# A change to a kernel

A Trainium2 kernel in raw Bass for eight cores. Each change is traced through the code before it is run; then its result is given, and at the end why.

## The inputs

From the reference program:

~~~python
D_MODEL = 1024
BATCH = 8
SEQ = 2048
DEPTH = 2
DEC_BATCH = 128
DEC_SEQ = 1
PAST_LEN = 16384
PAGE_SIZE = 128
N_MIXERS = 2
N_POOL_LAYERS = (DEPTH + N_MIXERS - 1) // N_MIXERS
N_CONV_LAYERS = DEPTH // N_MIXERS
POOL_WINDOWS = (2, 4, 8, 16)
N_POOL_GROUPS = len(POOL_WINDOWS)
POOL_GROUP = D_MODEL // N_POOL_GROUPS
POOL_STATE = max(POOL_WINDOWS) - 1
CONV_WIDTH = 3
CONV_STATE = CONV_WIDTH - 1
D_CONV = D_MODEL
D_FF = 4 * D_MODEL
N_MEM = 256
MEM_HEADS = 4
MEM_HEAD_DIM = D_MODEL // MEM_HEADS
EPS = 1e-6
kernel_name = "hybrid_pool_shortconv_memxattn_step"
def setup_inputs(seed: int = 0) -> dict:
    key = jax.random.key(seed)
    ks = jax.random.split(key, 24)
    f32 = jnp.float32
    nrm = lambda k, shape, s: jax.random.normal(k, shape, f32) * s
    gain = lambda k, shape: 1.0 + 0.05 * jax.random.normal(k, shape, f32)
    mem_shape = (DEPTH, DEC_BATCH, N_MEM, MEM_HEADS, MEM_HEAD_DIM)
    return {
        "x_prompt": nrm(ks[0], (BATCH, SEQ, D_MODEL), 1.0),
        "x_sample": nrm(ks[1], (DEC_BATCH, DEC_SEQ, D_MODEL), 1.0),
        "state_pool": nrm(ks[2], (N_POOL_LAYERS, DEC_BATCH, POOL_STATE, D_MODEL), 1.0),
        "state_conv": nrm(ks[3], (N_CONV_LAYERS, DEC_BATCH, CONV_STATE, D_CONV), 1.0),
        "cache_mem_k": nrm(ks[4], mem_shape, 1.0),
        "cache_mem_v": nrm(ks[5], mem_shape, 1.0),
        "mem_prompt": nrm(ks[6], (BATCH, N_MEM, D_MODEL), 1.0),
        "g_mix": gain(ks[7], (DEPTH, D_MODEL)),
        "g_attn": gain(ks[8], (DEPTH, D_MODEL)),
        "g_mem": gain(ks[9], (DEPTH, D_MODEL)),
        "g_ffn": gain(ks[10], (DEPTH, D_MODEL)),
        "g_final": gain(ks[11], (D_MODEL,)),
        "w_pool": nrm(ks[12], (N_POOL_LAYERS, N_POOL_GROUPS, POOL_GROUP, POOL_GROUP), POOL_GROUP ** -0.5),
        "pool_scale": 0.5 + 0.1 * jax.random.normal(ks[13], (N_POOL_LAYERS, D_MODEL), f32),
        "w_conv_in": nrm(ks[14], (N_CONV_LAYERS, D_MODEL, 3 * D_CONV), D_MODEL ** -0.5),
        "w_conv": nrm(ks[15], (N_CONV_LAYERS, CONV_WIDTH, D_CONV), CONV_WIDTH ** -0.5),
        "w_conv_out": nrm(ks[16], (N_CONV_LAYERS, D_CONV, D_MODEL), D_CONV ** -0.5),
        "w_q": nrm(ks[17], (DEPTH, D_MODEL, D_MODEL), D_MODEL ** -0.5),
        "w_kv": nrm(ks[18], (DEPTH, D_MODEL, 2 * D_MODEL), D_MODEL ** -0.5),
        "w_o": nrm(ks[19], (DEPTH, D_MODEL, D_MODEL), D_MODEL ** -0.5),
        "w_up": nrm(ks[20], (DEPTH, D_MODEL, D_FF), D_MODEL ** -0.5),
        "w_down": nrm(ks[21], (DEPTH, D_FF, D_MODEL), D_FF ** -0.5),
    }
~~~

## The kernel

This version passes the check below. Parts that the changes do not touch are left out, as marked.

~~~python
import contextlib
from bisect import bisect_right
import numpy as np
import concourse.bass as bass
import concourse.mybir as mybir
from concourse.bass_utils import run_bass_kernel_spmd
F32 = mybir.dt.float32
BF16 = mybir.dt.bfloat16
AF = mybir.ActivationFunctionType
ALU = mybir.AluOpType
AX = mybir.AxisListType
PE, ACT, DVE, POOL, SP = "pe", "act", "dve", "pool", "sp"
NCORES = 8
D = 1024
NCH = 8
SEQ = 2048
NS = 16
NTOK = SEQ + NS
# ... lines 19 to 24 stand in the diff
TW = 416
R_MIX, R_ATTN, R_MEM, R_FFN, R_FINAL, R_PSCALE, R_WCONV = 0, 2, 4, 6, 8, 9, 10
NGV = 13
NBC = 1536 + 4 * 48
POOL_WINDOWS = (2, 4, 8, 16)
class V:
    __slots__ = ("ap", "ivs", "excl")
    def __init__(self, ap, ivs, excl=False):
        self.ap, self.ivs, self.excl = ap, ivs, excl
class Op:
    __slots__ = ("eng", "kind", "fn", "chan", "idx", "sig", "val", "cwaits", "dwaits")
class Seg:
    __slots__ = ("w", "rc", "rd")
    def __init__(self):
        self.w, self.rc, self.rd = None, {}, []
    def copy(self):
        s = Seg()
        s.w, s.rc, s.rd = self.w, dict(self.rc), list(self.rd)
# ... lines 43 to 69 left out
class Prog:
# ... lines 71 to 74 left out
        self.last = {}
    def add(self, eng, kind, fn, reads, writes, chan=None, after=()):
        op = Op()
        op.eng, op.kind, op.fn, op.chan = eng, kind, fn, chan
# ... lines 79 to 101 left out
        op.dwaits = list(dw.items())
# ... lines 103 to 105 left out
        self.last[eng] = op
# ... lines 107 to 112 left out
def build_program():
    nc = bass.Bass("TRN2", target_bir_lowering=False)
    P = Prog()
    def din(name, shape):
        return nc.dram_tensor(name, list(shape), F32, kind="ExternalInput").ap()
    def dout(name, shape):
        return nc.dram_tensor(name, list(shape), F32, kind="ExternalOutput").ap()
    x_d = din("x", [SEQ, D])
    xs_d = din("xs", [NS, D])
    spool_d = din("spool", [NS * 15, D])
    sconv_d = din("sconv", [NS * 2, D])
    ck_d = din("ck", [2, NS, NMEM, D])
    cv_d = din("cv", [2, NS, NMEM, D])
    mem_d = din("mem", [NMEM, D])
    gv_d = din("gv", [NGV, D])
    ident_d = din("ident", [128, 128])
    bands_d = din("bands", [128, NBC])
    wpool_d = din("w_pool", [4, 256, 256])
    wcin_d = din("w_conv_in", [D, 3 * D])
    wcout_d = din("w_conv_out", [D, D])
    wq_d = din("w_q", [2, D, D])
    wkv_d = din("w_kv", [2, D, 2 * D])
    wo_d = din("w_o", [2, D, D])
    wup_d = din("w_up", [2, D, 4 * D])
    wdn_d = din("w_down", [2, 4 * D, D])
    y_d = dout("y", [SEQ, D])
    ys_d = dout("ys", [NS, D])
    npp_d = dout("npp", [15, D])
    ncp_d = dout("ncp", [2, D])
    mk_d = dout("mk", [2, NMEM, D])
# ... lines 143 to 148 stand in the diff
    def DV(ap):
        return V(ap, [])
    class T:
        def __init__(self, off, dt, shape):
            assert off % 4 == 0
            self.off, self.dt, self.shape = off, dt, tuple(shape)
            self.esz = 4 if dt == F32 else 2
            n = _prod(shape)
            self.nbytes = n * self.esz
            assert off + self.nbytes <= MEM_BYTES, (off, self.nbytes)
            base = MEM[:, off // 2: (off + self.nbytes) // 2]
            if dt == F32:
                base = base.bitcast(F32)
            if len(shape) == 2:
                base = base.rearrange("p (a b) -> p a b", a=shape[0])
            elif len(shape) == 3:
                base = base.rearrange("p (a b c) -> p a b c", a=shape[0], b=shape[1])
# ... lines 166 to 171 left out
        def __call__(self, *idx, p=None):
# ... lines 173 to 187 left out
            ivs = []
# ... lines 189 to 199 left out
    def sl(a, b):
        return slice(a, b)
    def PSv(bank, a, b, m=128):
        return V(PS[0:m, bank, a:b], [(PSB + bank * 2048, PSB + (bank + 1) * 2048)], excl=True)
    def PSr(bank, pat, m=128, **kw):
        return V(PS[0:m, bank, :].rearrange(pat, **kw), [(PSB + bank * 2048, PSB + (bank + 1) * 2048)], excl=True)
    bank_ctr = [0]
    bank_mod = [7]
    def nxt():
        b = bank_ctr[0] % bank_mod[0]
        bank_ctr[0] += 1
        return b
    top = [0]
    def palloc(dt, shape):
        t = T(top[0], dt, shape)
        top[0] += (t.nbytes + 63) // 64 * 64
        return t
    X = palloc(F32, [NCH, NTOK])
    U3 = palloc(BF16, [NCH, NTOK])
    WS = [palloc(BF16, [NCH, D]) for _ in range(3)]
    IDF = palloc(F32, [128])
    ONESB = palloc(BF16, [128])
# ... lines 222 to 232 stand in the diff
        def __init__(self):
            self.top = SCR0
        def alloc(self, dt, shape):
            t = T(self.top, dt, shape)
            self.top += (t.nbytes + 63) // 64 * 64
            assert self.top <= MEM_BYTES, ("scratch overflow", self.top - SCR0, SCR_BYTES)
            return t
    def mm(out, lhsT, rhs, start, stop):
        P.add(PE, "c", lambda e, o=out.ap, l=lhsT.ap, r=rhs.ap: e.matmul(out=o, lhsT=l, rhs=r, start=start, stop=stop),
              [lhsT, rhs], [out])
    def mmx(out, lhsT, rhs, start, stop, is_transpose=False):
        P.add(PE, "c", lambda e, o=out.ap, l=lhsT.ap, r=rhs.ap: e.matmul(out=o, lhsT=l, rhs=r, start=start, stop=stop,
                                                                   is_transpose=is_transpose, skip_group_check=True),
              [lhsT, rhs], [out])
    def tp(out, in_, ident):
        P.add(PE, "c", lambda e, o=out.ap, i=in_.ap, d=ident.ap: e.transpose(out=o, in_=i, identity=d), [in_, ident], [out])
    def act(out, in_, func, scale=1.0, bias=0.0):
        rd = [in_]
        sc = scale
        if isinstance(scale, V):
            rd.append(scale)
            sc = scale.ap
        P.add(ACT, "c", lambda e, o=out.ap, i=in_.ap: e.activation(out=o, in_=i, func=func, bias=bias, scale=sc), rd, [out])
    def stt(out, in0, scalar, in1, op0, op1, eng=DVE):
        rd = [in0, in1]
        sc = scalar
        if isinstance(scalar, V):
            rd.append(scalar)
            sc = scalar.ap
        P.add(eng, "c", lambda e, o=out.ap, a=in0.ap, b=in1.ap: e.scalar_tensor_tensor(out=o, in0=a, scalar=sc, in1=b, op0=op0, op1=op1),
              rd, [out])
    def tt(out, in0, in1, op, eng=DVE):
        P.add(eng, "c", lambda e, o=out.ap, a=in0.ap, b=in1.ap: e.tensor_tensor(out=o, in0=a, in1=b, op=op), [in0, in1], [out])
    def tsc(out, in0, s1, op0, eng=DVE):
        rd = [in0]
        sc = s1
        if isinstance(s1, V):
            rd.append(s1)
            sc = s1.ap
        P.add(eng, "c", lambda e, o=out.ap, a=in0.ap: e.tensor_scalar(out=o, in0=a, scalar1=sc, scalar2=None, op0=op0), rd, [out])
    def cp(out, in_, eng=DVE):
        if eng == ACT:
            P.add(ACT, "c", lambda e, o=out.ap, i=in_.ap: e.copy(out=o, in_=i), [in_], [out])
        else:
# ... lines 277 to 282 stand in the diff
        P.add(q, "d", lambda e, o=out.ap, i=in_.ap: e.dma_start(out=o, in_=i), [in_], [out], chan=chan, after=after)
    evac_ctr = [0]
    def evac_eng():
        evac_ctr[0] += 1
        return ACT if evac_ctr[0] % 2 else DVE
    def wsrc_sq(ap2d):
        return ap2d.rearrange("(kc p) e -> p kc e", p=128)
    wlist = []
    for l in range(2):
        wlist.append((f"wk{l}", wsrc_sq(wkv_d[l][:, 0:D])))
# ... lines 293 to 298 left out
        wlist.append((f"wq{l}", wsrc_sq(wq_d[l])))
        wlist.append((f"wo{l}", wsrc_sq(wo_d[l])))
        for qq in range(4):
            wlist.append((f"up{l}_{qq}", wsrc_sq(wup_d[l][:, qq * D:(qq + 1) * D])))
            wlist.append((f"dn{l}_{qq}", wsrc_sq(wdn_d[l][qq * D:(qq + 1) * D, :])))
    widx = {n: i for i, (n, _) in enumerate(wlist)}
    wloaded = [0]
    def wload_next():
# ... lines 307 to 310 left out
        dma(POOL, WS[i % 3](), DV(wlist[i][1]), f"w{i % 3}")
    def W(name):
        i = widx[name]
        assert i < wloaded[0], name
        return WS[i % 3]
    def wrelease(name):
        i = widx[name]
        while wloaded[0] <= i + 3 and wloaded[0] < len(wlist):
            wload_next()
# ... lines 320 to 330 stand in the diff
            tp(PSv(bk, c * 16, c * 16 + NGV), GV2(sl(c * 128, (c + 1) * 128), p=(0, NGV)), V(IDF.ap[0:NGV, 0:NGV], IDF().ivs))
        cp(G(sl(0, NCH), sl(0, NGV)), V(PS[:, bk, 0:128].rearrange("p (c r) -> p c r", c=NCH)[:, :, 0:NGV], PSv(bk, 0, 1).ivs, True))
    def mixer0_phase():
        bank_mod[0] = 8
        s2 = Scratch()
        s2.top = sc.top
        XS3 = [XS[0], XS[1], GVS, s2.alloc(F32, [D])]
        NXS = 4
        SQJ = s2.alloc(F32, [D])
        UTM = [s2.alloc(BF16, [D]) for _ in range(3)]
        GBC = s2.alloc(F32, [D])
        PLB = [s2.alloc(BF16, [NCH, 128]) for _ in range(2)]
        BANDS = s2.alloc(BF16, [NBC])
        WP = s2.alloc(BF16, [2, 4, 256])
        UF = s2.alloc(F32, [D])
        UCF = s2.alloc(F32, [D])
        WPF = T(UF.off, F32, [2, 4, 256])
# ... lines 348 to 363 left out
        dma(SP, GV2(p=(0, NGV)), DV(gv_d), "c")
        for cc in range(2):
            dma(SP, WPF(cc), DV(wpool_d[:, cc * 128:(cc + 1) * 128, :].rearrange("g p e -> p g e")), "c2")
        for cc in range(2):
# ... lines 368 to 370 left out
        def stA(tb):
            xs = XS3[tb % NXS]
            if tb >= 2:
                dma(SP, xs(), DV(x_d[tb * 128:(tb + 1) * 128, :]), f"xs{tb % NXS}")
            act(SQJ(), xs(), AF.Square)
            red(stat(tb, 0), SQJ())
            act(stat(tb, 1), stat(tb, 0), AF.Ln, scale=1.0 / D, bias=EPS)
            act(stat(tb, 2), stat(tb, 1), AF.Exp, scale=-0.5)
            stt(UTM[tb % 3](), xs(), stat(tb, 2), GBC(), ALU.mult, ALU.mult)
            if tb == 15:
                stt(UF(), xs(), stat(tb, 2), GBC(), ALU.mult, ALU.mult)
                dma(SP, DV(npp_d), UF(p=(113, 128)), "uf")
        def stB(tb):
            bks = [nxt(), nxt()]
            utm = UTM[tb % 3]
            for c in range(NCH):
                wi = c // 2
                out = PSv(bks[c // 4], (c % 4) * 128, (c % 4 + 1) * 128)
                if tb == 0:
                    mm(out, utm(sl(c * 128, (c + 1) * 128)), band(wi, 2), True, True)
                else:
                    mm(out, UTM[(tb - 1) % 3](sl(c * 128, (c + 1) * 128)), band(wi, 1), True, False)
                    mm(out, utm(sl(c * 128, (c + 1) * 128)), band(wi, 0), False, True)
            for half in range(2):
                cp(PLB[tb % 2](sl(half * 4, half * 4 + 4)), PSr(bks[half], "p (j t) -> p j t", j=4), eng=ACT)
        def stC(tb):
            bks = [nxt(), nxt()]
# ... lines 398 to 402 left out
            for g in range(4):
                for j in range(2):
                    ec = 2 * g + j
# ... lines 406 to 412 left out
        def wpiece():
            if not pieces:
                return
            wi_, kc = pieces.pop(0)
# ... lines 417 to 437 left out
        dma(SP, xs(p=(0, NS)), DV(xs_d), "xs2")
        bk = nxt()
# ... lines 440 to 444 left out
        red(STAT(0, sl(0, 1), p=P16), SQJ(p=P16))
        act(STAT(0, sl(1, 2), p=P16), STAT(0, sl(0, 1), p=P16), AF.Ln, scale=1.0 / D, bias=EPS)
        act(STAT(0, sl(2, 3), p=P16), STAT(0, sl(1, 2), p=P16), AF.Exp, scale=-0.5)
        stt(UCF(p=P16), xs(p=P16), STAT(0, sl(2, 3), p=P16), GBC(p=P16), ALU.mult, ALU.mult)
        cp(UCB(p=P16), UCF(p=P16), eng=ACT)
        dma(SP, DV(nps_d[:, 14, :]), UCF(p=P16), "ucf")
        bk = nxt()
# ... lines 452 to 459 left out
        bk = nxt()
        for g in range(4):
            for j in range(2):
                ec = 2 * g + j
# ... lines 464 to 467 left out
    def norm_a(c0, n, SQ):
        act(SQ(sl(0, NCH), sl(0, n)), X(sl(0, NCH), sl(c0, c0 + n)), AF.Square)
    def norm_b(c0, n, grow, outv, SQ, RSTD, extra=None):
        bk = nxt()
        for c in range(NCH):
            mm(PSv(bk, 0, n), ONESB(), SQ(c, sl(0, n)), c == 0, c == NCH - 1)
        act(PSv(bk, 0, n), PSv(bk, 0, n), AF.Ln, scale=1.0 / D, bias=EPS)
        act(RSTD(sl(0, n)), PSv(bk, 0, n), AF.Exp, scale=-0.5)
        for c in range(NCH):
            stt(outv(c), X(c, sl(c0, c0 + n)), G(c, sl(grow, grow + 1)), RSTD(sl(0, n)), ALU.mult, ALU.mult)
        if extra is not None:
            extra(RSTD)
    def norm(c0, n, grow, outv, SQ, RSTD, extra=None):
        norm_a(c0, n, SQ)
        norm_b(c0, n, grow, outv, SQ, RSTD, extra)
    def kv_phase(l, KT, VV):
        bank_mod[0] = 8
# ... lines 485 to 491 left out
        for nb in range(2):
# ... lines 493 to 501 left out
        bk = nxt()
        for c in range(NCH):
            mm(PSv(bk, 0, NMEM), ONESB(), SQM(c), c == 0, c == NCH - 1)
        act(PSv(bk, 0, NMEM), PSv(bk, 0, NMEM), AF.Ln, scale=1.0 / D, bias=EPS)
        act(RSM(), PSv(bk, 0, NMEM), AF.Exp, scale=-0.5)
# ... lines 507 to 510 left out
        for ep in range(4):
            bk = nxt()
            for j in range(2):
                ec = ep * 2 + j
# ... lines 515 to 519 left out
        for which, Wt, od in ((0, Wk, mk_d), (1, Wv, mv_d)):
            for nb in range(2):
                st = ST[si % 3]
                for half in range(2):
                    bk = nxt()
                    for kc in range(NCH):
                        mm(PSv(bk, 0, 512), MEMN(kc, sl(nb * 128, (nb + 1) * 128)), Wt(kc, sl(half * 512, (half + 1) * 512)),
                           kc == 0, kc == NCH - 1)
                    cp(st(sl(half * 512, (half + 1) * 512)), PSv(bk, 0, 512), eng=ACT)
                    if which == 1:
                        cp(VV(nb, sl(half * 512, (half + 1) * 512)), st(sl(half * 512, (half + 1) * 512)), eng=DVE)
                    yield
                dma(SP, DV(od[l, nb * 128:(nb + 1) * 128, :]), st(), f"st{si % 3}")
                si += 1
        wrelease(f"wk{l}")
        wrelease(f"wv{l}")
    kv_scr_top = [SCR0]
    KT = palloc(BF16, [NCH, NMEM])
    VV = palloc(BF16, [2, D])
    SCRB = top[0]
    class Scratch2(Scratch):
# ... lines 541 to 649 stand in the diff
        SQ = s2.alloc(BF16, [NCH, TW])
        RSTD = [s2.alloc(F32, [TW]) for _ in range(2)]
        UT = [s2.alloc(BF16, [NCH, TW]) for _ in range(2)]
        GC = [s2.alloc(F32, [TW]) for _ in range(2)]
        ACC = [s2.alloc(F32, [TW]) for _ in range(2)]
        CH = [s2.alloc(F32, [2 + TW]) for _ in range(2)]
        SCT = s2.alloc(F32, [NCH, NS, 2])
        NCt = s2.alloc(F32, [NCH, 2])
        CHS = s2.alloc(F32, [NCH, NS])
        STG = [s2.alloc(F32, [D]) for _ in range(2)]
        Wb, Wc, Wh = W("cin_b"), W("cin_c"), W("cin_h")
        dma(SP, STG[0](p=(0, 32)), DV(sconv_d), "stg0")
        bk = nxt()
        for c in range(NCH):
            tp(PSv(bk, c * 32, (c + 1) * 32), STG[0](sl(c * 128, (c + 1) * 128), p=(0, 32)), V(IDF.ap[0:32, 0:32], IDF().ivs))
        cp(SCT(), V(PS[:, bk, 0:256].rearrange("p (c b j) -> p c b j", c=NCH, b=NS), PSv(bk, 0, 1).ivs, True))
        dma(SP, DV(ncs_d[:, 0, :]), DV(sconv_d.rearrange("(b j) d -> b j d", j=2)[:, 1, :]), "d2d")
        def nA(ti):
            c0, n, npmt, ns = TILES[ti]
            norm_a(c0, n, SQ)
        def nB(ti):
            c0, n, npmt, ns = TILES[ti]
            norm_b(c0, n, R_MIX + 1, lambda c, n=n, ti=ti: UT[ti % 2](c, sl(0, n)), SQ, RSTD[ti % 2])
        def stB(ti, mid=None):
            c0, n, npmt, ns = TILES[ti]
            last = ti == NT - 1
            ut = UT[ti % 2]
# ... lines 677 to 705 left out
        for ti in range(NT):
# ... lines 707 to 712 left out
        bks = [nxt(), nxt()]
        for c in range(NCH):
            tp(PSv(bks[c // 4], (c % 4) * 128, (c % 4 + 1) * 128, m=2), NCt(c), IDF())
        for hf in range(2):
            cp(STG[0](sl(hf * 512, (hf + 1) * 512), p=(0, 2)), PSv(bks[hf], 0, 512, m=2), eng=evac_eng())
        dma(SP, DV(ncp_d), STG[0](p=(0, 2)), "stg0")
        bks = [nxt(), nxt()]
        for c in range(NCH):
            tp(PSv(bks[c // 4], (c % 4) * 128, (c % 4 + 1) * 128, m=NS), CHS(c), IDF())
        for hf in range(2):
            cp(STG[1](sl(hf * 512, (hf + 1) * 512), p=(0, NS)), PSv(bks[hf], 0, 512, m=NS), eng=evac_eng())
        dma(SP, DV(ncs_d[:, 1, :]), STG[1](p=(0, NS)), "stg1")
        Wco = W("cout")
        for ti in range(NT):
            c0, n, npmt, ns = TILES[ti]
            for ec in range(NCH):
                bk = nxt()
                for kc in range(NCH):
# ... lines 731 to 921 stand in the diff
            for fc in range(NCH):
                bk = nxt()
                for kc in range(NCH):
                    mm(PSv(bk, 0, n), Wu(kc, sl(fc * 128, (fc + 1) * 128)), U3(kc, sl(c0, c0 + n)), kc == 0, kc == NCH - 1)
                r = R[rc[0] % 4]
                rc[0] += 1
                act(r(sl(0, n)), PSv(bk, 0, n), AF.Relu)
                if fin and q == 3:
# ... lines 930 to 938 stand in the diff
            for ec in range(NCH):
                bk = nxt()
# ... lines 941 to 948 stand in the diff
            if ns:
                blocks.append((npmt, n, True))
            for a, b, is_s in blocks:
                m = b - a
                bks = [nxt(), nxt()]
                for c in range(NCH):
                    tp(PSv(bks[c // 4], (c % 4) * 128, (c % 4 + 1) * 128, m=m), X(c, sl(c0 + a, c0 + b)), IDF())
                k = stg_ctr[0] % 2
                stg_ctr[0] += 1
                st = STG[k]
                for hf in range(2):
                    act(SQT(sl(hf * 512, (hf + 1) * 512), p=(0, m)), PSv(bks[hf], 0, 512, m=m), AF.Square)
                red(SSs(sl(0, 1), p=(0, m)), SQT(p=(0, m)))
                act(SSs(sl(1, 2), p=(0, m)), SSs(sl(0, 1), p=(0, m)), AF.Ln, scale=1.0 / D, bias=EPS)
                act(SSs(sl(2, 3), p=(0, m)), SSs(sl(1, 2), p=(0, m)), AF.Exp, scale=-0.5)
                for hf in range(2):
                    stt(st(sl(hf * 512, (hf + 1) * 512), p=(0, m)), PSv(bks[hf], 0, 512, m=m), SSs(sl(2, 3), p=(0, m)),
                        GB(sl(hf * 512, (hf + 1) * 512), p=(0, m)), ALU.mult, ALU.mult)
                if is_s:
                    dma(SP, DV(ys_d), st(p=(0, m)), f"stg{k}")
# ... lines 969 to 1003 stand in the diff
        cnt = 0
        for op in P.q[e]:
            if op.kind == "c" and op.sig:
                cnt += 1
            op.val = cnt
    def emit(name, e):
        known = {}
        for op in P.q[name]:
            for d in op.cwaits:
# ... lines 1013 to 1030 left out
    with nc.Block() as block:
        @block.tensor
        def _(e):
            emit(PE, e)
        @block.scalar
        def _(e):
            emit(ACT, e)
        @block.vector
        def _(e):
            emit(DVE, e)
        @block.gpsimd
        def _(e):
            emit(POOL, e)
        @block.sync
        def _(e):
# ... lines 1046 to 1111 left out
~~~

## The check

Each version is built for the chip and then run in the instruction-level simulator with its race detector on. The run must end, and the outputs must be finite and agree with the reference within bounds. A version can fail by a data race, a semaphore race, a deadlock, NaN or inf, wrong values, a read of memory that it has not written, or a refusal by the build. The simulator fills memory that was never written with NaN and refuses most reads of bytes that still belong to an earlier tile.

## Change 1, to the kernel above

~~~diff
--- before.py
+++ after.py
@@ -19,6 +19,9 @@
 NMEM = 256
 EPS = 1e-6
 PSB = 1 << 24
+QDB = 1 << 28
+PZM = 66
+PZW = 64 + PZM
 MEM_BYTES = 212480
 TILES = [(0, 416, 416, 0), (416, 416, 416, 0), (832, 416, 416, 0), (1248, 416, 416, 0), (1664, 400, 384, 16)]
 NT = len(TILES)
@@ -143,6 +146,7 @@
     mv_d = dout("mv", [2, NMEM, D])
     nps_d = dout("nps", [NS, 15, D])
     ncs_d = dout("ncs", [NS, 2, D])
+    qd_d = nc.dram_tensor("qd", [2, NS, D], BF16, kind="Internal").ap()
     es = contextlib.ExitStack()
     MEM = es.enter_context(nc.sbuf_tensor("MEM", [128, MEM_BYTES // 2], BF16))
     PS = es.enter_context(nc.psum_tensor("PS", [128, 8, 512], F32))
@@ -222,11 +226,10 @@
     G = palloc(F32, [NCH, 16])
     INV = palloc(F32, [16])
     HALO = palloc(F32, [NCH, 2])
-    PB = palloc(BF16, [NS, 2, 4])
-    SS = palloc(F32, [NS, 2, 4])
-    QS = palloc(BF16, [D])
-    RDS = palloc(F32, [NS, 4])
-    OTS = palloc(BF16, [NCH, NS])
+    PBC = palloc(BF16, [4, 2 * NS])
+    SS = palloc(F32, [NS, 4, 2])
+    RDEN = palloc(F32, [1])
+    IDB = palloc(BF16, [128])
     SCR0 = top[0]
     SCR_BYTES = MEM_BYTES - SCR0
     class Scratch:
@@ -277,6 +280,9 @@
             P.add(eng, "c", lambda e, o=out.ap, i=in_.ap: e.tensor_copy(out=o, in_=i), [in_], [out])
     def red(out, in_, eng=DVE):
         P.add(eng, "c", lambda e, o=out.ap, i=in_.ap: e.tensor_reduce(out=o, in_=i, axis=AX.X, op=ALU.add), [in_], [out])
+    def ttr(out, in0, in1, acc):
+        P.add(DVE, "c", lambda e, o=out.ap, a=in0.ap, b=in1.ap, c=acc.ap: e.scalar_tensor_tensor(
+            out=o, in0=a, scalar=1.0, in1=b, op0=ALU.mult, op1=ALU.mult, accum_out=c), [in0, in1], [out, acc])
     def memset(out, val, eng=DVE):
         P.add(eng, "c", lambda e, o=out.ap: e.memset(o, val), [], [out])
     def dma(q, out, in_, chan, after=()):
@@ -320,11 +326,12 @@
     sc = Scratch()
     XS = [sc.alloc(F32, [D]) for _ in range(2)]
     GVS = sc.alloc(F32, [D])
-    dma(SP, IDF(), DV(ident_d), "c")
+    dma(SP, IDF(), DV(ident_d), "id")
     memset(ONESB(), 1.0)
     for j in range(15):
         memset(INV(sl(j, j + 1)), 1.0 / (j + 1))
     memset(HALO(), 0.0)
+    cp(IDB(), IDF())
     def build_gains(GV2):
         bk = nxt()
         for c in range(NCH):
@@ -541,109 +548,6 @@
         def __init__(self):
             self.top = SCRB
     kv_scr_top[0] = SCRB
-    def pool_phase(kvgen):
-        s2 = Scratch2()
-        WP = s2.alloc(BF16, [2, 4, 256])
-        SQ = s2.alloc(BF16, [NCH, TW])
-        PL = s2.alloc(BF16, [NCH, TW])
-        UBS = [s2.alloc(BF16, [NCH, 16 + TW]) for _ in range(2)]
-        RSTDS = [s2.alloc(F32, [TW]) for _ in range(2)]
-        U15 = s2.alloc(F32, [NCH, 16])
-        FX = s2.alloc(F32, [16])
-        SW = s2.alloc(F32, [NCH, NS])
-        TA = [s2.alloc(F32, [16 + TW]) for _ in range(4)]
-        TB = [s2.alloc(F32, [16 + TW]) for _ in range(4)]
-        STG = [T(U3.off + i * 4096, F32, [D]) for i in range(2)]
-        SPT = T(U3.off + 8192, F32, [NCH, NS, 16])
-        for cc in range(2):
-            dma(POOL, WP(cc), DV(wpool_d[:, cc * 128:(cc + 1) * 128, :].rearrange("g p e -> p g e")), "wp")
-        memset(UBS[0](sl(0, NCH), sl(0, 16)), 0.0)
-        dma(SP, STG[0](), DV(spool_d[0:128, :]), "stg0")
-        dma(SP, STG[1](p=(0, 112)), DV(spool_d[128:240, :]), "stg1")
-        for cpair in range(4):
-            bk = nxt()
-            for j in range(2):
-                c = cpair * 2 + j
-                tp(PSv(bk, j * 256, j * 256 + 128), STG[0](sl(c * 128, (c + 1) * 128)), IDF())
-                tp(PSv(bk, j * 256 + 128, j * 256 + 240), STG[1](sl(c * 128, (c + 1) * 128), p=(0, 112)),
-                   V(IDF.ap[0:112, 0:112], IDF().ivs))
-            for j in range(2):
-                c = cpair * 2 + j
-                cp(SPT(c, sl(0, NS), sl(0, 15)),
-                   V(PS[:, bk, j * 256:j * 256 + 240].rearrange("p (b j) -> p b j", b=NS), PSv(bk, 0, 1).ivs, True),
-                   eng=evac_eng())
-        dma(SP, DV(nps_d[:, 0:14, :]), DV(spool_d.rearrange("(b j) d -> b j d", j=15)[:, 1:15, :]), "d2d")
-        def do_norm(ti):
-            c0, n, npmt, ns = TILES[ti]
-            last = ti == NT - 1
-            UBt = UBS[ti % 2]
-            def extra(RS, c0=c0, n=n, npmt=npmt):
-                for c in range(NCH):
-                    stt(SPT(c, sl(0, NS), 15), X(c, sl(c0 + npmt, c0 + n)), G(c, sl(R_MIX, R_MIX + 1)),
-                        RS(sl(npmt, n)), ALU.mult, ALU.mult)
-                    stt(U15(c, sl(0, 15)), X(c, sl(c0 + npmt - 15, c0 + npmt)), G(c, sl(R_MIX, R_MIX + 1)),
-                        RS(sl(npmt - 15, npmt)), ALU.mult, ALU.mult)
-            if ti > 0:
-                pn = TILES[ti - 1][2]
-                cp(UBt(sl(0, NCH), sl(0, 16)), UBS[(ti - 1) % 2](sl(0, NCH), sl(pn, pn + 16)))
-            norm(c0, n, R_MIX + 0, lambda c, n=n: UBt(c, sl(16, 16 + n)), SQ, RSTDS[ti % 2], extra if last else None)
-        do_norm(0)
-        for ti in range(NT):
-            c0, n, npmt, ns = TILES[ti]
-            last = ti == NT - 1
-            E = 16 + npmt
-            UB = UBS[ti % 2]
-            if not last:
-                do_norm(ti + 1)
-            for c in range(NCH):
-                g = c // 2
-                L = g + 1
-                w = 1 << L
-                we = POOL if c >= 4 else DVE
-                pi = 0 if c < 4 else 1 + (c - 4) % 3
-                ta, tb = TA[pi], TB[pi]
-                tt(ta(sl(2, E)), UB(c, sl(2, E)), UB(c, sl(1, E - 1)), ALU.add, eng=we)
-                if L >= 2:
-                    tt(tb(sl(4, E)), ta(sl(4, E)), ta(sl(2, E - 2)), ALU.add, eng=we)
-                if L >= 3:
-                    tt(ta(sl(8, E)), tb(sl(8, E)), tb(sl(4, E - 4)), ALU.add, eng=we)
-                if L >= 4:
-                    tt(tb(sl(16, E)), ta(sl(16, E)), ta(sl(8, E - 8)), ALU.add, eng=we)
-                al = ta if L in (1, 3) else tb
-                stt(PL(c, sl(0, npmt)), al(sl(16, E)), 1.0 / w, UB(c, sl(16, E)), ALU.mult, ALU.subtract)
-                if ti == 0:
-                    tt(FX(sl(0, w - 1)), al(sl(16, 16 + w - 1)), INV(sl(0, w - 1)), ALU.mult)
-                    tt(PL(c, sl(0, w - 1)), FX(sl(0, w - 1)), UB(c, sl(16, 16 + w - 1)), ALU.subtract)
-            if last:
-                for g in range(4):
-                    w = 1 << (g + 1)
-                    red(SW(sl(2 * g, 2 * g + 2), sl(0, NS)), SPT(sl(2 * g, 2 * g + 2), sl(0, NS), sl(16 - w, 16)))
-                    stt(PL(sl(2 * g, 2 * g + 2), sl(npmt, n)), SW(sl(2 * g, 2 * g + 2), sl(0, NS)), 1.0 / w,
-                        SPT(sl(2 * g, 2 * g + 2), sl(0, NS), 15), ALU.mult, ALU.subtract)
-            for g in range(4):
-                for j in range(2):
-                    ec = 2 * g + j
-                    bk = nxt()
-                    for cc in range(2):
-                        mm(PSv(bk, 0, n), WP(cc, g, sl(j * 128, (j + 1) * 128)), PL(2 * g + cc, sl(0, n)), cc == 0, cc == 1)
-                    stt(X(ec, sl(c0, c0 + n)), PSv(bk, 0, n), G(ec, sl(R_PSCALE, R_PSCALE + 1)), X(ec, sl(c0, c0 + n)),
-                        ALU.mult, ALU.add)
-            for _ in range(3):
-                next(kvgen, None)
-        for _ in kvgen:
-            pass
-        bks = [nxt(), nxt()]
-        for c in range(NCH):
-            tp(PSv(bks[c // 4], (c % 4) * 128, (c % 4 + 1) * 128, m=15), U15(c, sl(0, 15)), IDF())
-        for hf in range(2):
-            cp(STG[0](sl(hf * 512, (hf + 1) * 512), p=(0, 15)), PSv(bks[hf], 0, 512, m=15), eng=evac_eng())
-        dma(SP, DV(npp_d), STG[0](p=(0, 15)), "stg0")
-        bks = [nxt(), nxt()]
-        for c in range(NCH):
-            tp(PSv(bks[c // 4], (c % 4) * 128, (c % 4 + 1) * 128, m=NS), SPT(c, sl(0, NS), 15), IDF())
-        for hf in range(2):
-            cp(STG[1](sl(hf * 512, (hf + 1) * 512), p=(0, NS)), PSv(bks[hf], 0, 512, m=NS), eng=evac_eng())
-        dma(SP, DV(nps_d[:, 14, :]), STG[1](p=(0, NS)), "stg1")
     def conv_phase():
         bank_mod[0] = 8
         s2 = Scratch2()
@@ -731,191 +635,187 @@
                     mm(PSv(bk, 0, n), Wco(kc, sl(ec * 128, (ec + 1) * 128)), U3(kc, sl(c0, c0 + n)), kc == 0, kc == NCH - 1)
                 tt(X(ec, sl(c0, c0 + n)), PSv(bk, 0, n), X(ec, sl(c0, c0 + n)), ALU.add)
         wrelease("cout")
-    def attn_phase(l):
+    def layer(l):
+        fin = l == 1
         bank_mod[0] = 7
         s2 = Scratch2()
         SQ = s2.alloc(BF16, [NCH, TW])
-        QT = s2.alloc(BF16, [NCH, TW])
-        BT = [s2.alloc(BF16, [NCH, TW]) for _ in range(2)]
-        PT = [s2.alloc(BF16, [2, TW]) for _ in range(2)]
+        HB = [s2.alloc(BF16, [NCH, TW]) for _ in range(2)]
+        o = s2.top
+        PT = [T(o + i * 1664, BF16, [2, TW]) for i in range(2)]
+        RD = [T(o + 3328 + i * 1664, F32, [TW]) for i in range(2)]
+        R = [s2.alloc(F32, [TW]) for _ in range(4)]
+        assert R[0].off == o and s2.top == o + 4 * 1664
         RSTD = [s2.alloc(F32, [TW]) for _ in range(2)]
-        RD = [s2.alloc(F32, [TW]) for _ in range(2)]
-        KS = [T(U3.off + i * 4096, F32, [D]) for i in range(4)]
-        VS = [T(U3.off + 16384 + i * 2048, BF16, [2, 512]) for i in range(4)]
-        PRf = [T(U3.off + 24576 + i * 4096, F32, [D]) for i in range(2)]
-        PR = [T(U3.off + 24576 + i * 4096, F32, [4, 256]) for i in range(2)]
-        assert 24576 + 8192 <= U3.nbytes
+        so = s2.top
+        KS = [s2.alloc(F32, [D]) for _ in range(2)]
+        VS = [s2.alloc(BF16, [2, 512]) for _ in range(4)]
         QBC = [s2.alloc(BF16, [D]) for _ in range(2)]
-        SEL = s2.alloc(BF16, [NS, 128])
-        RDSf = T(RDS.off, F32, [NS * 4])
+        QS = T(QBC[1].off, BF16, [D])
+        PZ = [s2.alloc(BF16, [4, PZW]) for _ in range(2)]
+        OSN = T(KS[0].off, F32, [512])
         Wq, Wo = W(f"wq{l}"), W(f"wo{l}")
-        cp(SEL(p=(0, NS)), V(IDF.ap[0:NS, 0:NS].unsqueeze(2).broadcast_to([NS, NS, 128]), IDF().ivs))
-        seq = [4, 0, 1, 2, 3]
-        def N2(k):
-            N2a(k)
-            N2b(k)
-        def N2a(k):
-            c0, n, npmt, ns = TILES[seq[k]]
-            norm_a(c0, n, SQ)
-        def N2b(k):
-            c0, n, npmt, ns = TILES[seq[k]]
-            norm_b(c0, n, R_ATTN + l, lambda c, n=n, k=k: BT[k % 2](c, sl(0, n)), SQ, RSTD[k % 2])
-        def Q(k, mid=None):
+        seq = [0, 4, 1, 2, 3]
+        for i in range(2):
+            memset(PZ[i](), 0.0, eng=POOL)
+        def nslot(ti):
+            return RSTD[ti % 2]
+        def norm_h(ti, half):
+            c0, n, npmt, ns = TILES[ti]
+            act(SQ(sl(half * 4, half * 4 + 4), sl(0, n)), X(sl(half * 4, half * 4 + 4), sl(c0, c0 + n)), AF.Square)
+        def norm_t(ti, grow):
+            c0, n, npmt, ns = TILES[ti]
+            norm_b(c0, n, grow, lambda c, c0=c0, n=n: U3(c, sl(c0, c0 + n)), SQ, nslot(ti))
+        def Qgroup(k, ec):
             ti = seq[k]
             c0, n, npmt, ns = TILES[ti]
-            ut = BT[k % 2]
-            for ec in range(NCH):
+            bk = nxt()
+            for kc in range(NCH):
+                mm(PSv(bk, 0, n), Wq(kc, sl(ec * 128, (ec + 1) * 128)), U3(kc, sl(c0, c0 + n)), kc == 0, kc == NCH - 1)
+            cp(HB[k % 2](ec, sl(0, n)), PSv(bk, 0, n), eng=ACT)
+        def Ogroup(ti, ec):
+            c0, n, npmt, ns = TILES[ti]
+            bk = nxt()
+            for kc in range(NCH):
+                mm(PSv(bk, 0, n), Wo(kc, sl(ec * 128, (ec + 1) * 128)), U3(kc, sl(c0, c0 + n)), kc == 0, kc == NCH - 1)
+            tt(X(ec, sl(c0, c0 + n)), PSv(bk, 0, n), X(ec, sl(c0, c0 + n)), ALU.add)
+        def S(k, h):
+            npmt = TILES[seq[k]][2]
+            qt, pt = HB[k % 2], PT[h % 2]
+            for ncx in range(2):
                 bk = nxt()
-                for kc in range(NCH):
-                    mm(PSv(bk, 0, n), Wq(kc, sl(ec * 128, (ec + 1) * 128)), ut(kc, sl(0, n)), kc == 0, kc == NCH - 1)
-                cp(QT(ec, sl(0, n)), PSv(bk, 0, n), eng=ACT)
-                if ec == 3 and mid is not None:
-                    mid()
-            if ns:
-                for hf in range(2):
-                    bk = nxt()
-                    for kc in range(NCH):
-                        mm(PSv(bk, 0, 512, m=NS), ut(kc, sl(npmt, n)), Wq(kc, sl(hf * 512, (hf + 1) * 512)), kc == 0, kc == NCH - 1)
-                    cp(QS(sl(hf * 512, (hf + 1) * 512), p=(0, NS)), PSv(bk, 0, 512, m=NS), eng=ACT)
-        def ATT(k, slot=None):
-            ti = seq[k]
-            c0, n, npmt, ns = TILES[ti]
-            ot = BT[k % 2]
-            def S(h):
-                pt = PT[h % 2]
+                for j in range(2):
+                    mm(PSv(bk, 0, npmt), KT(2 * h + j, sl(ncx * 128, (ncx + 1) * 128)), qt(2 * h + j, sl(0, npmt)), j == 0, j == 1)
+                act(pt(ncx, sl(0, npmt)), PSv(bk, 0, npmt), AF.Exp, scale=1.0 / 16.0)
+        def PVh(k, h):
+            c0, n, npmt, ns = TILES[seq[k]]
+            pt, rd = PT[h % 2], RD[h % 2]
+            bd = nxt()
+            bo = [nxt(), nxt()]
+            for ncx in range(2):
+                mm(PSv(bd, 0, npmt), ONESB(), pt(ncx, sl(0, npmt)), ncx == 0, ncx == 1)
+            for j in range(2):
                 for ncx in range(2):
-                    bk = nxt()
-                    for j in range(2):
-                        mm(PSv(bk, 0, npmt), KT(2 * h + j, sl(ncx * 128, (ncx + 1) * 128)), QT(2 * h + j, sl(0, npmt)), j == 0, j == 1)
-                    act(pt(ncx, sl(0, npmt)), PSv(bk, 0, npmt), AF.Exp, scale=1.0 / 16.0)
-            def PVh(h):
-                pt = PT[h % 2]
-                bo = [nxt(), nxt()]
-                bd = nxt()
-                for ncx in range(2):
-                    mm(PSv(bd, 0, npmt), ONESB(), pt(ncx, sl(0, npmt)), ncx == 0, ncx == 1)
-                for j in range(2):
-                    for ncx in range(2):
-                        mm(PSv(bo[j], 0, npmt), VV(ncx, sl((2 * h + j) * 128, (2 * h + j + 1) * 128)), pt(ncx, sl(0, npmt)),
-                           ncx == 0, ncx == 1)
-                act(PSv(bd, 0, npmt), PSv(bd, 0, npmt), AF.Ln)
-                act(RD[h % 2](sl(0, npmt)), PSv(bd, 0, npmt), AF.Exp, scale=-1.0)
-                for j in range(2):
-                    tt(ot(2 * h + j, sl(0, npmt)), PSv(bo[j], 0, npmt), RD[h % 2](sl(0, npmt)), ALU.mult)
-            S(0)
-            for h in range(4):
-                if h + 1 < 4:
-                    S(h + 1)
-                PVh(h)
-                if slot is not None:
-                    slot(h)
-        def O(k, mid=None):
-            ti = seq[k]
-            c0, n, npmt, ns = TILES[ti]
-            ot = BT[k % 2]
-            for ec in range(NCH):
-                bk = nxt()
-                for kc in range(NCH):
-                    mm(PSv(bk, 0, npmt), Wo(kc, sl(ec * 128, (ec + 1) * 128)), ot(kc, sl(0, npmt)), kc == 0, kc == NCH - 1)
-                tt(X(ec, sl(c0, c0 + npmt)), PSv(bk, 0, npmt), X(ec, sl(c0, c0 + npmt)), ALU.add)
-                if ec == 3 and mid is not None:
-                    mid()
-        def SD(b):
+                    mm(PSv(bo[j], 0, npmt), VV(ncx, sl((2 * h + j) * 128, (2 * h + j + 1) * 128)), pt(ncx, sl(0, npmt)),
+                       ncx == 0, ncx == 1)
+            act(PSv(bd, 0, npmt), PSv(bd, 0, npmt), AF.Ln)
+            act(rd(sl(0, npmt)), PSv(bd, 0, npmt), AF.Exp, scale=-1.0)
+            for j in range(2):
+                tt(U3(2 * h + j, sl(c0, c0 + npmt)), PSv(bo[j], 0, npmt), rd(sl(0, npmt)), ALU.mult)
+        def QD(a, b):
+            return [(QDB + l * 65536 + a * 2048, QDB + l * 65536 + b * 2048)]
+        def sample_q(k):
+            npmt = TILES[seq[k]][2]
+            bk = nxt()
+            psb = PS[0:NS, bk, :].bitcast(BF16)
+            iv = PSv(bk, 0, 1).ivs
+            for c in range(NCH):
+                tp(V(psb[:, c * 128:(c + 1) * 128], iv, True), HB[k % 2](c, sl(npmt, npmt + NS)), IDB())
+            cp(QS(p=(0, NS)), V(psb, iv, True), eng=ACT)
+            dma(SP, V(qd_d[l], QD(0, NS)), QS(p=(0, NS)), "qd")
+        def SDK(b):
             for ncx in range(2):
-                i = (2 * b + ncx) % 4
-                dma(SP, KS[i](), DV(ck_d[l, b, ncx * 128:(ncx + 1) * 128, :]), f"ks{i}")
+                dma(SP, KS[ncx](), DV(ck_d[l, b, ncx * 128:(ncx + 1) * 128, :]), f"ks{ncx}")
+            dma(SP, QBC[b % 2](), V(qd_d[l, b:b + 1, :].broadcast_to([128, D]), QD(b, b + 1)), f"qb{b % 2}")
+        def SDV(b):
             for hf in range(2):
                 i = (2 * b + hf) % 4
                 dma(POOL, VS[i](), DV(cv_d[l, b].rearrange("(nc p) e -> p nc e", p=128)[:, :, hf * 512:(hf + 1) * 512]), f"vs{i}")
         def SA(b):
             qb = QBC[b % 2]
-            for h2 in range(2):
-                bk = nxt()
-                mm(PSv(bk, 0, 512), SEL(b, p=(0, NS)), QS(sl(h2 * 512, (h2 + 1) * 512), p=(0, NS)), True, True)
-                cp(qb(sl(h2 * 512, (h2 + 1) * 512)), PSv(bk, 0, 512), eng=ACT)
             for ncx in range(2):
-                i = (2 * b + ncx) % 4
-                tt(PRf[ncx](), KS[i](), qb(), ALU.mult)
-                red(SS(b, ncx), PR[ncx]())
+                for h in range(4):
+                    a = sl(h * 256, (h + 1) * 256)
+                    ttr(KS[ncx](a), KS[ncx](a), qb(a), SS(b, ncx * 2 + h // 2, sl(h % 2, h % 2 + 1)))
         def SE(b):
-            act(PB(b), SS(b), AF.Exp, scale=1.0 / 16.0)
+            act(PBC(sl(0, 4), sl(2 * b, 2 * b + 2)), SS(b), AF.Exp, scale=1.0 / 16.0)
+            cp(PZ[b % 2](sl(0, 4), sl(64, 66)), PBC(sl(0, 4), sl(2 * b, 2 * b + 2)))
         def SB(b):
             for ncx in range(2):
-                mm(PSv(7, 128 + b * 4, 128 + b * 4 + 4), ONESB(), PB(b, ncx), ncx == 0, ncx == 1)
-            for hf in range(2):
-                i = (2 * b + hf) % 4
-                for cc in range(4):
-                    c = hf * 4 + cc
-                    h = c // 2
-                    for ncx in range(2):
-                        mm(PSv(7, c * 16 + b, c * 16 + b + 1), VS[i](ncx, sl(cc * 128, (cc + 1) * 128)), PB(b, ncx, sl(h, h + 1)),
-                           ncx == 0, ncx == 1)
-        N2(0)
-        Q(0)
-        SD(0)
+                for hf in range(2):
+                    w0 = 64 - (hf * 32 + 2 * b)
+                    mm(PSv(7, 0, 512, m=PZM), PZ[b % 2](ncx * 2 + hf, sl(w0, w0 + PZM)), VS[(2 * b + hf) % 4](ncx),
+                       b == 0 and ncx == 0 and hf == 0, b == NS - 1 and ncx == 1 and hf == 1)
         sctr = [0]
-        def sample_slot():
-            b = sctr[0]
-            if 0 < b <= NS:
-                SE(b - 1)
-                SB(b - 1)
-            if b + 1 < NS:
-                SD(b + 1)
-            if b < NS:
-                SA(b)
+        def slot():
+            i = sctr[0]
             sctr[0] += 1
-        def make_slot(k):
-            def slot(h):
-                if h == 0 and k + 1 < 5:
-                    N2a(k + 1)
-                if h == 1 and k + 1 < 5:
-                    N2b(k + 1)
-                if h == 1 or h == 3:
-                    sample_slot()
-            return slot
+            if 0 <= i - 1 < NS:
+                SE(i - 1)
+            if 0 <= i - 2 < NS:
+                SB(i - 2)
+            if i < NS:
+                SDV(i)
+                SA(i)
+            if i + 1 < NS:
+                SDK(i + 1)
+        def sample_end():
+            bk = nxt()
+            for ncx in range(2):
+                lw = V(PBC.ap[:, 2 * ncx:2 * ncx + 2, :].rearrange("p a b -> p (a b)"), PBC(sl(2 * ncx, 2 * ncx + 2)).ivs)
+                mm(PSv(bk, 0, 1, m=64), lw, ONESB(sl(0, 1)), ncx == 0, ncx == 1)
+            P.add(DVE, "c", lambda e, o=RDEN(p=(0, 64)).ap, i=PSv(bk, 0, 1, m=64).ap: e.reciprocal(out=o, in_=i),
+                  [PSv(bk, 0, 1, m=64)], [RDEN(p=(0, 64))])
+            tsc(OSN(p=(0, 64)), PSv(7, 0, 512, m=64), RDEN(p=(0, 64)), ALU.mult)
+            bk = nxt()
+            for cc in range(4):
+                tp(PSv(bk, cc * 64, cc * 64 + 64), OSN(sl(cc * 128, (cc + 1) * 128), p=(0, 64)), V(IDF.ap[0:64, 0:64], IDF().ivs))
+            pv = PS[:, bk, 0:256].rearrange("p (c f b h) -> p f c b h", c=4, f=2, b=NS, h=2)
+            ov = U3.ap.rearrange("p (f q) t -> p f q t", f=2)
+            for h2 in range(2):
+                for hf in range(2):
+                    c = hf * 4 + 2 * h2
+                    cp(V(ov[:, hf, 2 * h2:2 * h2 + 2, SEQ:NTOK], U3(sl(c, c + 2), sl(SEQ, NTOK)).ivs),
+                       V(pv[:, hf, 2 * h2:2 * h2 + 2, :, h2], PSv(bk, 0, 1).ivs, True))
+        for half in range(2):
+            norm_h(seq[0], half)
+        norm_t(seq[0], R_ATTN + l)
+        for half in range(2):
+            norm_h(seq[1], half)
+        for ec in range(NCH):
+            Qgroup(0, ec)
+            if ec == 3:
+                norm_t(seq[1], R_ATTN + l)
         for k in range(5):
-            ATT(k, make_slot(k))
-            O(k, sample_slot)
+            big = []
             if k + 1 < 5:
-                Q(k + 1, sample_slot)
-        while sctr[0] <= NS:
-            sample_slot()
-        assert sctr[0] > NS
-        wrelease(f"wq{l}")
-        def finish():
-            act(PSv(7, 128, 192), PSv(7, 128, 192), AF.Ln)
-            act(RDSf(), PSv(7, 128, 192), AF.Exp, scale=-1.0)
-            for c in range(NCH):
-                tt(OTS(c), PSv(7, c * 16, c * 16 + 16), RDS(sl(0, NS), c // 2), ALU.mult)
-            for ec in range(NCH):
-                bk = nxt()
-                for kc in range(NCH):
-                    mm(PSv(bk, 0, NS), Wo(kc, sl(ec * 128, (ec + 1) * 128)), OTS(kc), kc == 0, kc == NCH - 1)
-                tt(X(ec, sl(SEQ, NTOK)), PSv(bk, 0, NS), X(ec, sl(SEQ, NTOK)), ALU.add)
-            wrelease(f"wo{l}")
-        return finish
-    def mlp_phase(l, finish_attn):
-        bank_mod[0] = 7
-        fin = l == 1
-        s2 = Scratch() if fin else Scratch2()
-        SQ = s2.alloc(BF16, [NCH, TW])
-        RSTD = [s2.alloc(F32, [TW]) for _ in range(2)]
-        H = [s2.alloc(BF16, [NCH, TW]) for _ in range(2)]
-        R = [s2.alloc(F32, [TW]) for _ in range(4)]
-        if fin:
-            STG = [s2.alloc(F32, [D]) for _ in range(2)]
-            GB = s2.alloc(F32, [D])
-            SQT = s2.alloc(F32, [D])
-            SSs = s2.alloc(F32, [4])
-            dma(SP, GB(), DV(gv_d[R_FINAL:R_FINAL + 1, :].broadcast_to([128, D])), "gb")
+                big += [lambda ec=ec: Qgroup(k + 1, ec) for ec in range(NCH)]
+            if k > 0 and seq[k - 1] != 4:
+                big += [lambda ec=ec: Ogroup(seq[k - 1], ec) for ec in range(NCH)]
+            nb = len(big)
+            if k == 1:
+                sample_q(1)
+                SDK(0)
+            nrm = (seq[k + 2], R_ATTN + l) if k + 2 < 5 else ((k - 3, R_FFN + l))
+            S(k, 0)
+            for h in range(4):
+                if h < 3:
+                    S(k, h + 1)
+                if h < 2:
+                    norm_h(nrm[0], h)
+                for f in big[nb * 2 * h // 8: nb * (2 * h + 1) // 8]:
+                    f()
+                PVh(k, h)
+                if h == 2:
+                    norm_t(*nrm)
+                for f in big[nb * (2 * h + 1) // 8: nb * (2 * h + 2) // 8]:
+                    f()
+                if k > 0 and h > 0:
+                    slot()
+            if k == 3:
+                wrelease(f"wq{l}")
+        for ec in range(NCH):
+            Ogroup(seq[4], ec)
+            if ec == 1:
+                slot()
+            if ec in (2, 4):
+                norm_h(2, ec // 2 - 1)
+            if ec == 6:
+                norm_t(2, R_FFN + l)
+        H = [HB[1], HB[0]]
         rc = [0]
         stg_ctr = [0]
-        def N3(ti):
-            c0, n, npmt, ns = TILES[ti]
-            if ti == NT - 1:
-                finish_attn()
-            norm(c0, n, R_FFN + l, lambda c, c0=c0, n=n: U3(c, sl(c0, c0 + n)), SQ, RSTD[ti % 2])
-        def stA(q, ti, j):
+        def stA(q, ti, j, mid=None):
             c0, n, npmt, ns = TILES[ti]
             Wu = W(f"up{l}_{q}")
             h = H[j % 2]
@@ -930,9 +830,11 @@
                     act(h(fc, sl(0, n)), r(sl(0, n)), AF.Square)
                 else:
                     tt(h(fc, sl(0, n)), r(sl(0, n)), r(sl(0, n)), ALU.mult)
+                if mid is not None:
+                    mid(fc)
             if ti == NT - 1:
                 wrelease(f"up{l}_{q}")
-        def stB(q, ti, j):
+        def stB(q, ti, j, mid=None):
             c0, n, npmt, ns = TILES[ti]
             Wd = W(f"dn{l}_{q}")
             h = H[j % 2]
@@ -941,8 +843,20 @@
                 for fc in range(NCH):
                     mm(PSv(bk, 0, n), Wd(fc, sl(ec * 128, (ec + 1) * 128)), h(fc, sl(0, n)), fc == 0, fc == NCH - 1)
                 tt(X(ec, sl(c0, c0 + n)), PSv(bk, 0, n), X(ec, sl(c0, c0 + n)), ALU.add)
+                if mid is not None:
+                    mid(ec)
             if ti == NT - 1:
                 wrelease(f"dn{l}_{q}")
+        if fin:
+            fo = [so]
+            def falloc(dt, shape):
+                t = T(fo[0], dt, shape)
+                fo[0] += t.nbytes
+                return t
+            STG = [falloc(F32, [D]) for _ in range(2)]
+            GB = falloc(F32, [D])
+            SQT = falloc(F32, [D])
+            SSs = falloc(F32, [4])
         def final_tile(ti):
             c0, n, npmt, ns = TILES[ti]
             blocks = [(a, min(npmt, a + 128), False) for a in range(0, npmt, 128)]
@@ -969,35 +883,48 @@
                 else:
                     dma(SP, DV(y_d[c0 + a:c0 + b, :]), st(p=(0, m)), f"stg{k}")
         items = [(q, ti) for q in range(4) for ti in range(NT)]
-        N3(0)
-        N3(1)
-        stA(0, 0, 0)
+        def midA(fc):
+            if fc in (2, 6) and sctr[0] < NS + 2:
+                slot()
+        def n3_hook(ti):
+            def f(ec):
+                if ec in (0, 2):
+                    norm_h(ti, ec // 2)
+                if ec == 4:
+                    norm_t(ti, R_FFN + l)
+            return f
+        stA(0, 0, 0, midA)
         pend = []
         for j, (q, ti) in enumerate(items):
-            if q == 0 and ti + 2 < NT:
-                N3(ti + 2)
+            if j == 3:
+                while sctr[0] < NS + 2:
+                    slot()
+                sample_end()
+                for ec in range(NCH):
+                    Ogroup(4, ec)
+                wrelease(f"wo{l}")
+                for half in range(2):
+                    norm_h(4, half)
+                norm_t(4, R_FFN + l)
+                if fin:
+                    dma(SP, GB(), DV(gv_d[R_FINAL:R_FINAL + 1, :].broadcast_to([128, D])), "gb")
             if j + 1 < len(items):
-                stA(items[j + 1][0], items[j + 1][1], j + 1)
+                stA(items[j + 1][0], items[j + 1][1], j + 1, midA if j < 2 else None)
             if fin and pend:
                 final_tile(pend.pop(0))
-            stB(q, ti, j)
+            stB(q, ti, j, n3_hook(3) if j == 0 else None)
             if fin and q == 3:
                 pend.append(ti)
-                if ti == NT - 1:
-                    while pend:
-                        final_tile(pend.pop(0))
         while fin and pend:
             final_tile(pend.pop(0))
     mixer0_phase()
     for _ in kv_phase(0, KT, VV):
         pass
-    fin = attn_phase(0)
-    mlp_phase(0, fin)
+    layer(0)
     for _ in kv_phase(1, KT, VV):
         pass
     conv_phase()
-    fin = attn_phase(1)
-    mlp_phase(1, fin)
+    layer(1)
     sems = {e: es.enter_context(nc.semaphore(f"s_{e}")) for e in (PE, ACT, DVE, POOL)}
     chans = {c: es.enter_context(nc.semaphore(f"c_{c}")) for c in P.chan_count}
     for e in (PE, ACT, DVE, POOL, SP):
~~~

### Trace

1. Hunks in order.
 - Constants QDB, PZM=66, PZW=130.
 - New Internal DRAM tensor `qd` [2,16,1024] BF16.
 - Persistent tiles: PB, QS, RDS, OTS go; SS changes shape; PBC, RDEN, IDB come.
 - New helper `ttr`, a `scalar_tensor_tensor` with `accum_out`.
 - IDF's DMA moves from channel "c" to "id"; `cp(IDB(), IDF())` is added.
 - `pool_phase` is deleted.
 - `attn_phase` and `mlp_phase` become `layer(l)`: HB, PT/RD under R, KS, VS, QBC, PZ, a rolling PSUM sum in bank 7, and `sample_end`.
 - stA/stB gain `mid`; the final tiles sit at `so`; the driver calls `layer(0)` and `layer(1)`.

2. Space, in bytes.
 - X 66048 + U3 33024 + WS 49152 = 148224. IDF 512, ONESB 256, G 512, INV 64, HALO 64, PBC 256, SS 512, RDEN 64, IDB 256 give SCR0 = 150720. KT and VV add 8192, so SCRB = 158912.
 - In `layer`: SQ 6656, HB 13312, R 6656, RSTD 3328 give so = 188864. KS 8192, VS 8192, QBC 4096, PZ 2×1088 = 2176 reach 211520, below 212480.
 - The persistent set shrinks (3328 to 1088), so other phases gain room. `falloc` takes 16400 of the 22656 bytes after `so`.
 - R slots are 1664 bytes, a multiple of 64, so the assert on `R[0].off` holds.

3. Do the removed names have remaining users? The driver calls `mixer0_phase`, not `pool_phase`, and no printed line uses QS, PB or OTS outside the rewritten code. `QS` is redefined over QBC[1].

4. IDB: DVE casts IDF fp32 to bf16 after the "id" DMA. With its own channel, that early wait cannot be filled by the GV2 DMA on "c". First reader: `sample_q`.

5. `sample_q(1)`: seq[1]=4, so npmt=384 and HB[1] columns 384..400 are read, written by Qgroup(1,·) during k=0 with n=400. Each `tp` takes [128,16] bf16 to [16,128] bf16 in a bitcast bank; eight fill 1024 bf16, exactly 2 KiB. The PSUM page says transposes write the input dtype, pairs land correctly at unit step and even counts, and ACT may read any dtype. ACT copies to QS.

6. Is the DRAM round trip ordered? The write carries `QD(0, NS)`, the reads `QD(b, b + 1)`, at QDB + l·65536 + b·2048: row b lies inside the written interval, so `P.add` sees the dependency. The Trainium skill on DMA engines says queue order does not order two DMAs and a completion semaphore does; the interval makes that wait arise the same way as for SBUF. The tracker body is left out. QBC[1] is overwritten by SDK(1), after the qd DMA reads QS: a tracked WAR on the same bytes.

7. Slots. `slot()` runs for k=1..4, h=1..3: 12. The O loop at ec 1 makes 13; midA adds 2 in stA(0,0,0), 2 in item 1, then 1 in item 2 (guard 18). So i=0..17: SE(15) at 16, SB(15) at 17. First trip: SDK(0) was issued at k=1; slot 0 does SDV(0), SA(0), SDK(1). Middle, i=8: SE(7) writes PZ[1], last read by SB(5) at slot 7; SB(6) reads VS[0..1] and PZ[0]; SDV(8) then rewrites VS[0..1], after SB(6) in program order. KS is rewritten by SDK(9) after SA(8). All waits point backwards, so no cycle.

8. `ttr` is in place on KS: same elements in and out, two tensor inputs, all from partition 0. Accumulator cell SS(b, ncx·2+h//2, h%2) covers all eight cells. Does the accumulator sum, and from a fresh start? The vector pages say such ops write out an accumulator, but the Trainium skill does not state the reduction of this form; this stays a residual doubt.

9. SB window. PZ holds data at columns 64,65 and zeros elsewhere from the POOL memset. w0 = 64 − (hf·32+2b): b=0,hf=0 gives 64..130, the full width; b=7,hf=0 gives 50..116; b=15,hf=1 gives 2..68. Data lands on output row hf·32+2b+h. Rows 64 and 65 receive zeros. start is true only at the first matmul, stop at the last; every matmul writes the same 66×512 region. Can another group clear bank 7? `bank_mod[0] = 7` keeps `nxt` on 0..6, so no.

10. `sample_end`. lw flattens PBC rows 2ncx, 2ncx+1 to 64 columns indexed hf·32+2b+h, matching the rows above; summing over ncx and partitions gives the denominator of the right head. OSN lies on KS[0], after SA(15). Each transpose puts column cc·64+row; `(c f b h)` is 4·2·16·2 = 256. For hf=1, h2=1 chunks 6,7 read cc 2,3 at h=1: head 3, correct. U3 columns 2048..2064 receive the result.

11. Is U3 reused too early? U3 tile 4 holds the queries' norm, consumed by Qgroup(1) at k=0. PVh(1) writes columns 0..384 of it; Ogroup(4) is skipped at k=2 (`seq[k - 1] != 4`) and runs at j==3 after `sample_end`. Nothing else writes tile 4 between: norms at k=3, k=4, the O loop and the hook go to tiles 0, 1, 2, 3. Their Ogroups precede: tile 0 at k=1, tile 1 at k=3, tile 2 at k=4, tile 3 in the O loop. The hook at j=0 precedes stA(tile 3) at j=2.

12. SQ: each pair of `norm_h` is followed by its `norm_t` before the next pair. The prologue leaves seq[1] in SQ until ec==3; k=0 then starts seq[2]. The lambdas over k are called inside their own iteration. For nb=8 or 16 the eight slices cover the list.

13. Weights. wq is released after Qgroup(4,·) at k=3, which loads dn0 before stB needs it. wo is released at j==3, loading up1, and up0 then in stA(tile 4). The assertion in `W` holds.

14. Final stage: STG covers KS, GB covers VS[0..1], SQT VS[2..3], SSs QBC[0]. GB's DMA comes after `sample_end`; final tiles start at q==3. `pend` drains tile 4 after the loop.

15. Weighing. Suspicions about space, the sliding window, the DRAM hop and the deferred tile 4 all close. The riskiest new access is the qd write and broadcast read, closed by `QD(0, NS)` covering `QD(b, b + 1)`. What remains is the accumulator's reduction in `ttr`, which would give wrong values if not a fresh sum. The forecast is a pass.

Verdict before the run: it passes the check (chance of passing: 82 in 100).

### Result

The version passed the check. It also gave the right result on a Trainium2 chip.

## Why change 1 passed

A near version failed with a semaphore race:

~~~text
SemaphoreRace: DVE (I-13761) waits for semaphore $104 c_c >= 16, which can be met by SP (I-17601) (incremented it to 16) and also by SP (I-17606) (incremented it to 32): on hardware the wait may pass after either.
~~~

From that version to this one:

~~~diff
--- before.py
+++ after.py
@@ -327,5 +327,5 @@
     XS = [sc.alloc(F32, [D]) for _ in range(2)]
     GVS = sc.alloc(F32, [D])
-    dma(SP, IDF(), DV(ident_d), "c")
+    dma(SP, IDF(), DV(ident_d), "id")
     memset(ONESB(), 1.0)
     for j in range(15):
~~~

The easiest place to break is the new `cp(IDB(), IDF())`, a DVE read of IDF issued as soon as IDF is loaded. The later load `dma(SP, GV2(p=(0, NGV)), DV(gv_d), "c")` is also on SP, and no printed line orders it after that copy's wait or after the increments of the IDF load. This version loads IDF with `dma(SP, IDF(), DV(ident_d), "id")`, so the copy's count of 16 can come only from the IDF load.

The near version differs in that one line, with "c". Its message has DVE I-13761 waiting for `c_c >= 16`, which SP I-17601 (to 16) and SP I-17606 (to 32) can both meet. The message does not name the buffers, but the two versions differ only in the channel of the IDF load: I-17601 is that load and I-13761 the copy that reads it, while I-17606 is likely the GV2 load, the only other printed load on "c".

The rule is in the message and in the Trainium skill on DMA engines: two DMAs in flight on one semaphore can fill a count before the first has fully landed. On a chip IDB could then be copied from a partly loaded IDF; the near version on a chip is not run.

The kernel before the change also used "c" for both loads. It had no such early DVE copy: its printed DVE copy of IDF, into `SEL`, came in `attn_phase`, after `mixer0_phase`. The first printed reader of IDF, the transposes in `build_gains`, also reads GV2 and so needs both loads.

The trace in hindsight. The forecast was right. Step 4 decided it: "With its own channel, that early wait cannot be filled by the GV2 DMA on "c"" is the near version's fault and its cure. Step 15 ranked the qd round trip as riskiest instead. The sums recount: 150720, 158912, 188864 and 211520 bytes, 18 slots, windows 50..116 and 2..68. Step 6 rested on the left-out tracker body, as it said. The passing runs, in the simulator and on the chip, settle step 8's doubt that `accum_out` gives a fresh sum, and the qd order for those runs. Step 5's bf16 transposes into a bitcast bank also hold there.

To carry over. When a change adds an earlier reader of a DMA-loaded buffer, check whether that load's semaphore is shared with another DMA whose increments are ordered neither after the new wait nor after that load's increments. If it is, the lower count can be met by either.
